# A change to a kernel

A Trainium2 kernel in Tile. Each change is traced through the code before it is run; then its result is given, and at the end why.

## The inputs

From the reference program:

~~~python
D_MODEL = 1024
BATCH = 1
SEQ = 512
DEPTH = 2
GRID_W = 64
CTX_LEN = 256
N_MIXERS = 3
N_MOD = 9
D_FF = 2816
MACARON_W = 0.5
NORM_EPS = 1e-6
NEG_INF = -1e9
DA_HEADS = 8
DA_HEAD_DIM = 64
DA_Q_BLOCK = 128
ROPE_BASE = 10000.0
ROPE_PAIRS = DA_HEAD_DIM // 4
NA_HEADS = 16
NA_HEAD_DIM = D_MODEL // NA_HEADS
NA_ROWS = 8
NA_COLS = 16
RW_HEAD = 64
RW_HEADS = D_MODEL // RW_HEAD
RW_DECAY_LORA = 64
RW_AAA_LORA = 64
RW_GATE_LORA = 160
RW_LN_EPS = 64e-5
kernel_name = 'hybrid_diffattn_natten_rwkv7_dit'
_drawn_inputs = setup_inputs
def setup_inputs(seed: int = 0) -> dict:
    key = jax.random.key(seed)
    ks = iter(jax.random.split(key, 48))
    f32 = jnp.float32
    D, F = D_MODEL, D_FF
    n_a, n_b, n_c = [len(range(m, DEPTH, N_MIXERS)) for m in range(N_MIXERS)]
    def nrm(shape, scale):
        return jax.random.normal(next(ks), shape, f32) * scale
    def gain(shape):
        return 1.0 + nrm(shape, 0.05)
    return {
        'x': nrm((BATCH, SEQ, D), 1.0),
        'c': nrm((BATCH, D), 1.0),
        'ctx': nrm((BATCH, CTX_LEN, D), 1.0),
        'c_ctx': nrm((D,), 1.0),
        'ada_w': nrm((DEPTH, D, N_MOD * D), 0.5 * D ** -0.5),
        'ada_b': nrm((DEPTH, N_MOD * D), 0.02),
        'norm_g': gain((DEPTH, 6, D)),
        'ffn_w_in': nrm((DEPTH, 2, D, 2 * F), D ** -0.5),
        'ffn_w_out': nrm((DEPTH, 2, F, D), F ** -0.5),
        'da_w_in': nrm((n_a, D, 3 * D), D ** -0.5),
        'da_w_out': nrm((n_a, D, D), D ** -0.5),
        'da_lambda': nrm((n_a, 4, DA_HEAD_DIM), 0.1),
        'da_subln_g': gain((n_a, 2 * DA_HEAD_DIM)),
        'na_w_in': nrm((n_b, D, 3 * D), D ** -0.5),
        'na_w_out': nrm((n_b, D, D), D ** -0.5),
        'na_rpb': nrm((n_b, NA_HEADS, 2 * NA_ROWS - 1, 2 * NA_COLS - 1), 0.2),
        'rw_mu': jax.random.uniform(next(ks), (n_c, 6, D), f32),
        'rw_w_in': nrm((n_c, D, 3 * D), D ** -0.5),
        'rw_w_out': nrm((n_c, D, D), D ** -0.5),
        'rw_w0': jax.random.uniform(next(ks), (n_c, 2, D), f32, -6.0, -1.0),
        'rw_w1': nrm((n_c, 2, D, RW_DECAY_LORA), D ** -0.5),
        'rw_w2': nrm((n_c, 2, RW_DECAY_LORA, D), 0.1 * RW_DECAY_LORA ** -0.5),
        'rw_a0': nrm((n_c, 2, D), 0.1),
        'rw_a1': nrm((n_c, 2, D, RW_AAA_LORA), D ** -0.5),
        'rw_a2': nrm((n_c, 2, RW_AAA_LORA, D), RW_AAA_LORA ** -0.5),
        'rw_g1': nrm((n_c, D, RW_GATE_LORA), D ** -0.5),
        'rw_g2': nrm((n_c, RW_GATE_LORA, D), RW_GATE_LORA ** -0.5),
        'rw_k_k': 0.85 + nrm((n_c, D), 0.05),
        'rw_k_a': gain((n_c, D)),
        'rw_r_k': nrm((n_c, RW_HEADS, RW_HEAD), 0.1),
        'rw_ln_g': gain((n_c, D)),
        'rw_ln_b': nrm((n_c, D), 0.02),
    }
def setup_inputs(seed=0):
    import zlib
    import numpy as np
    out = dict(_drawn_inputs(seed))
    spreads = {}
    factors = {'da_subln_g': 3.453, 'na_rpb': 5.283}
    for name, (base, spread) in spreads.items():
        noise = np.random.default_rng([zlib.crc32(name.encode()), seed]).standard_normal(out[name].shape)
        drawn = base * np.exp(spread * noise) if base else spread * noise
        out[name] = __import__('jax').numpy.asarray(drawn.astype(out[name].dtype))
    for name, factor in factors.items():
        out[name] = (out[name] * factor).astype(out[name].dtype)
    return out
~~~

## The kernel

This version passes the check below. Parts that the changes do not touch are left out, as marked.

~~~python
import math
from contextlib import ExitStack, contextmanager
import concourse.bass as bass
import concourse.tile as tile
from concourse import mybir
from concourse.masks import make_identity
from concourse._compat import with_exitstack
STAGE = 0
F32 = mybir.dt.float32
F32R = mybir.dt.float32r
BF16 = mybir.dt.bfloat16
AF = mybir.ActivationFunctionType
ALU = mybir.AluOpType
AX = mybir.AxisListType
PSUM = bass.MemoryType.PSUM
DRAM = bass.MemoryType.DRAM
P = 128
D = 1024
KC = D // P
DFF = 2816
NF = DFF // P
NCTX = 256
NLAT = 512
NTOK = NCTX + NLAT
NT = NTOK // P
# ... lines 26 to 43 left out
    da_subln: bass.AP,
    na_w_in: bass.AP,
    na_w_out: bass.AP,
    rpb_pad: bass.AP,
    rope_cs: bass.AP,
    na_neg: bass.AP,
    out: bass.AP,
):
    nc = tc.nc
    const = ctx.enter_context(tc.tile_pool(name="const", bufs=1))
# ... lines 54 to 60 stand in the diff
    meanmat = const.tile([P, P], F32, name="meanmat")
    nc.vector.memset(meanmat, 1.0 / 128.0)
    mhalf = const.tile([P, 1], F32, name="mhalf")
    nc.vector.memset(mhalf, -0.5)
    epsc = const.tile([P, 1], F32, name="epsc")
    nc.vector.memset(epsc, EPS)
    pick = const.tile([P, 2, 2], F32R, name="pick")
    pick32 = pick.bitcast(F32)
# ... lines 69 to 74 stand in the diff
    odram = [dram.tile([P, NTOK], F32, name=f"od{u}") for u in range(KC)]
    mdram = [[dram.tile([2, D], F32, name=f"md{l}_{m}") for m in range(9)] for l in range(2)]
# ... lines 77 to 85 stand in the diff
        if dst is None:
            hi = wpool.tile(shape, F32R, tag="whi", name=name + "h")
            lo = wpool.tile(shape, F32R, tag="wlo", name=name + "l")
        else:
            hi, lo = dst
        nc.scalar.copy(hi, src)
        nc.vector.tensor_tensor(out=lo, in0=src, in1=hi.bitcast(F32), op=ALU.subtract)
        return hi, lo
    def mm3(ps, lhs, rhs, first=True, last=True):
        for n, (i, j) in enumerate(PASSES):
            nc.tensor.matmul(ps, lhsT=lhs[i], rhs=rhs[j], start=first and n == 0, stop=last and n == 2)
    svec = const.tile([P, 2 * KC], F32, name="svec")
# ... lines 98 to 126 stand in the diff
                w, ada_w[l, k2 * 256 : (k2 + 1) * 256, m * D : (m + 1) * D].rearrange("(k p) n -> p k n", p=P)
# ... lines 128 to 139 stand in the diff
            w = pool.tile([P, D], F32, tag="araw", name=f"ar{l}{m}{k}", bufs=2)
            nc.sync.dma_start(w, ada_w[l, k * P : (k + 1) * P, m * D : (m + 1) * D])
            for j, acc in enumerate(accs):
                if k == 0:
                    nc.vector.tensor_scalar(acc, w, s2[:, j, k : k + 1], None, ALU.mult)
                else:
                    nc.vector.scalar_tensor_tensor(acc, w, s2[:, j, k : k + 1], acc, ALU.mult, ALU.add)
            yield
        hl = []
        for j, acc in enumerate(accs):
            hi = pool.tile([P, D], F32R, tag="ahi", name=f"ahi{j}_{l}{m}")
            nc.scalar.copy(hi, acc)
            lo = pool.tile([P, D], F32R, tag="alo", name=f"alo{j}_{l}{m}")
# ... lines 153 to 158 stand in the diff
            ops = [(j, x) for j, pr in enumerate(hl) for x in pr]
            for n, (j, x) in enumerate(ops):
                nc.tensor.matmul(
                    ps[0:2, :], lhsT=pick[:, j, :], rhs=x[:, hf * 512 : (hf + 1) * 512],
# ... lines 163 to 169 stand in the diff
        for j in kinds:
            r = pool.tile([P, D], F32, tag=f"{tag}{j}", name=f"{tag}{j}_{l}{m}")
            nc.sync.dma_start(r, mdram[l][m][j].partition_broadcast(P))
            got[j] = r
        return got
    def kind(t):
        return 1 if t < 2 else 0
    def rstd_of(pool, src, junk, name):
        ss = pool.tile([P, 1], F32, tag="ss", name=name + "s", bufs=4)
        nc.scalar.activation(junk, src, AF.Square, scale=1.0 / 32.0, accum_out=ss)
        r = pool.tile([P, 1], F32, tag="rs", name=name + "r", bufs=4)
# ... lines 181 to 195 stand in the diff
            tp = tp.rearrange("p (k n) -> p k n", k=n)
            for k in range(n):
                nc.tensor.transpose(tp[:, k, :], un[:, (k0 + k) * P : (k0 + k + 1) * P], ident)
            cs = (slice(None), slice(k0, k0 + n), slice(t * P, (t + 1) * P))
# ... lines 200 to 205 stand in the diff
        return h
    def post_steps(pool, tiles, ys, hs, rows, later, name):
        yns, rs = [], []
        for n, t in enumerate(tiles):
            yn = pool.tile([P, D], F32, tag="yn", name=f"{name}_{t}n", bufs=3)
            rs.append(rstd_of(pool, ys[n], yn, f"{name}_{t}y"))
            yns.append(yn)
# ... lines 213 to 238 stand in the diff
        def add(self, g):
            self.gens.append(g)
        def step(self, n=1):
            for _ in range(n):
                while self.gens:
                    try:
                        next(self.gens[0])
                        break
                    except StopIteration:
                        self.gens.pop(0)
# ... lines 249 to 263 left out
    def sublayer_posts(pool, tiles, ys, hs, l, m_gate, nxt, name, later):
        kinds = sorted({kind(t) for t in tiles})
        grow = rows_for(pool, l, m_gate, kinds, "G")
        if nxt is not None:
            arow = rows_for(pool, nxt[0], nxt[1] + 1, kinds, "A")
            brow = rows_for(pool, nxt[0], nxt[1], kinds, "B")
            rows = {"G": grow, "A": arow, "B": brow}
        else:
            rows = {"G": grow}
        g = post_steps(pool, tiles, ys, hs, rows, later, name)
        next(g)
        if later:
            late.append(g)
        else:
            for _ in g:
                pass
    late = []
    def late_step(n=1):
        for _ in range(n):
            while late:
                if next(late[0], "end") == "end":
# ... lines 285 to 291 stand in the diff
            c0 = tiles[0] * P
            cols = slice(c0, c0 + n)
            nm = f"f{l}{j}{si}"
            ys = [psum_y(f"{nm}y{t}") for t in tiles]
            pend = None
            for f in range(NF):
                if f % 2 == 0:
                    ra = wraw([P, KC, 256], f"{nm}a{f}")
                    nc.sync.dma_start(ra, w_in[:, f * P : f * P + 256].rearrange("(k p) n -> p k n", p=P))
                    rb = wraw([P, KC, 256], f"{nm}b{f}")
# ... lines 302 to 311 left out
                sa = pool.tile([P, 3 * P], F32, tag="sa", name=f"{nm}sa{f}")
                nc.scalar.activation(sa[:, 0:n], pa[:, 0:n], AF.Silu)
                pb = psum_g(f"{nm}pb{f}")
                for k in range(KC):
                    mm3(pb[:, 0:n], [w[:, k, :] for w in wb], (uhi[:, k, cols], ulo[:, k, cols]), k == 0, k == KC - 1)
                h = pool.tile([P, 3 * P], F32, tag="hf", name=f"{nm}h{f}")
                nc.vector.tensor_tensor(out=h[:, 0:n], in0=pb[:, 0:n], in1=sa[:, 0:n], op=ALU.mult)
                hh = pool.tile([P, 3 * P], F32R, tag="hh", name=f"{nm}hh{f}")
                hl = pool.tile([P, 3 * P], F32R, tag="hl", name=f"{nm}hl{f}")
                split(h[:, 0:n], None, "", (hh[:, 0:n], hl[:, 0:n]))
                late_step()
                wo = split(ro[:, e, :], [P, D], f"{nm}wo{f}")
# ... lines 324 to 332 stand in the diff
            sublayer_posts(pool, tiles, ys, hs, l, 6 * j + 2, nxt, nm, si + 1 < len(sets) or more)
        work.drain()
    def outproj(pool, l, w_out, sets, nxt, more=False):
        for si, tiles in enumerate(sets):
            n = len(tiles) * P
# ... lines 338 to 345 stand in the diff
                wo = split(ro[:, u % 2, :], [P, D], f"{nm}w{u}")
                o = pool.tile([P, 3 * P], F32, tag="hf", name=f"{nm}o{u}")
                nc.sync.dma_start(o[:, 0:n], odram[u][:, cols])
                hh = pool.tile([P, 3 * P], F32R, tag="hh", name=f"{nm}hh{u}")
                hl = pool.tile([P, 3 * P], F32R, tag="hl", name=f"{nm}hl{u}")
                split(o[:, 0:n], None, "", (hh[:, 0:n], hl[:, 0:n]))
                accumulate(ys, tiles, (hh, hl), wo, u == 0, u == KC - 1)
                late_step(2)
            sublayer_posts(pool, tiles, ys, hs, l, 5, nxt, nm, si + 1 < len(sets) or more)
    def raw_cols(w, c0, nm):
# ... lines 356 to 358 left out
    def v_steps(pool, w, p2, nm, got):
        raw = raw_cols(w, 2 * D + p2 * 256, f"{nm}rv{p2}")
        parts = [split(raw[:, 4 * q : 4 * q + 4, :], [P, 4, 256], f"{nm}wv{p2}{q}") for q in range(2)]
# ... lines 362 to 364 left out
        for tt in range(NT // 2):
            ps = psum_g(f"{nm}pv{p2}{tt}").rearrange("p (j n) -> p j n", j=2)
# ... lines 367 to 380 left out
    def project(wp, lo, n, nm, evac):
        ps = psum_g(nm)
# ... lines 383 to 388 left out
    def pump(gen, n):
        for _ in range(n):
            if next(gen, "end") == "end":
                return
    def attend(nslot, qk, vs, scores, values, rate, pattern):
        def stream():
            v = iter(())
            for u in range(1, 8):
                if u % 2 == 1 and u < 7:
                    v = vs((u + 1) // 2)
                g = qk(u)
                for x in pattern:
                    src = v if x == "V" else g
                    if next(src, "end") != "end":
                        yield u
                for src in [g] + ([v] if u % 2 == 0 else []):
                    for _ in src:
                        yield u
                yield -u
        filler = stream()
        ready = [0]
        def fill(n, need=0):
            while n > 0 or ready[0] < need:
                x = next(filler, None)
                if x is None:
                    return
                if x < 0:
                    ready[0] = -x
                n -= x > 0
        g, v = qk(0), vs(0)
        for x in pattern:
# ... lines 420 to 443 stand in the diff
        nc.sync.dma_start(lv, da_lambda.rearrange("a d -> (a d)").partition_broadcast(P).rearrange("p (a d) -> p a d", a=4))
        lp = pool.tile([P, 2, 64], F32, name="lp", bufs=1)
        lv2 = lv.rearrange("p (b c) d -> p b c d", c=2)
        nc.vector.tensor_tensor(out=lp, in0=lv2[:, :, 0, :], in1=lv2[:, :, 1, :], op=ALU.mult)
# ... lines 448 to 454 stand in the diff
        def roped(wp, scale, u, x, got):
            nm = f"da{x}{u}"
            hi = pool.tile([P, NTOK], F32R, tag=f"{x}h", name=nm + "h", bufs=2)
            lo = pool.tile([P, NTOK], F32R, tag=f"{x}l", name=nm + "l", bufs=2)
            got[x] = (hi, lo)
            def plain(ps):
                c = slice(0, NCTX)
                nc.scalar.activation(hi[:, c], ps, AF.Copy, scale=scale)
                nc.vector.scalar_tensor_tensor(lo[:, c], ps, scale, hi[:, c].bitcast(F32), ALU.mult, ALU.subtract)
            def rotated(ps):
# ... lines 465 to 475 left out
        raws = {}
        made = [dict() for _ in range(8)]
        def qk(u):
            e = u % 2
            if e == 0:
                for n, x in enumerate("qk"):
                    raws[x] = raw_cols(w, n * D + u * P, f"dar{x}{u}")
            for x, scale in (("q", 0.125), ("k", 1.0)):
                wp = split(raws[x][:, :, e * P : (e + 1) * P], [P, KC, P], f"daw{x}{u}")
                yield from roped(wp, scale, u, x, made[u])
# ... lines 486 to 536 stand in the diff
            sq, oo = made[u]["sq"], made[u]["oo"]
            vc = slice((u % 2) * P, (u % 2 + 1) * P)
            av = psum_g(f"av{u}{qp}")[:, 0:256]
            for kt in range(nkt):
                mm3(av, [x[:, kt, vc] for x in made[u]["v"]], [x[:, kt, :] for x in pt], kt == 0, kt == nkt - 1)
            cols = slice(qp * 256, (qp + 1) * 256)
            nc.scalar.activation(sq[:, cols], av, AF.Square)
# ... lines 544 to 557 stand in the diff
        nc.sync.dma_start(neg, na_neg)
        first = (0, 0, 1, 2)
        count = (2, 3, 3, 2)
        masks = (0, 2, 2, 5)
        cover = ((0, 256), (0, 384), (128, 384), (256, 256))
        def plain(wp, scale, u, x, regions, got):
            nm = f"na{x}{u}"
            hi = pool.tile([P, NTOK], F32R, tag=f"{x}h", name=nm + "h", bufs=2)
            lo = pool.tile([P, NTOK], F32R, tag=f"{x}l", name=nm + "l", bufs=2)
            got[x] = (hi, lo)
# ... lines 568 to 574 left out
        made = [dict() for _ in range(8)]
        def qk(u):
# ... lines 577 to 583 left out
        def vs(p2):
            yield from v_steps(pool, w, p2, "na", made[2 * p2])
            made[2 * p2 + 1]["v"] = made[2 * p2]["v"]
        def bias_of(head):
            bp = pool.tile([P, 265], F32, tag="bp", name=f"bp{head}", bufs=2)
            nc.sync.dma_start(bp, rpb_pad[head])
            bias = pool.tile([P, 7, P], F32, tag="bias", name=f"bias{head}", bufs=2)
            for m, dl in enumerate((0, 1, -1, 0, 1, -1, 0)):
                base = bp[:, 16 * (dl + 1) : 16 * (dl + 1) + 1]
                view = bass.AP(tensor=base.tensor, offset=base.offset, ap=[list(base.ap[0]), [31, 8], [1, 16]])
                nc.gpsimd.tensor_tensor(
                    out=bias[:, m, :].rearrange("p (a b) -> p a b", a=8), in0=view,
                    in1=neg[:, m, :].rearrange("p (a b) -> p a b", a=8), op=ALU.add,
# ... lines 597 to 660 stand in the diff
            for kt in range(6):
                c0, n = (0, NLAT) if kt < 2 else cover[kt - 2]
                mm3(av[:, c0 : c0 + n], [x[:, kt, vc] for x in made[u]["v"]],
                    [x[:, kt, c0 : c0 + n] for x in pt], kt == 0, kt == 5)
            if j == 0:
                made[u]["oo"] = pool.tile([P, NLAT], F32, tag="oo", name=f"oo{u}", bufs=2)
            rows = slice(64 * j, 64 * j + 64)
# ... lines 668 to 674 stand in the diff
            work.add(mods_steps(pool, l, m, both))
# ... lines 676 to 700 stand in the diff
        for t in range(from_t, NT):
# ... lines 702 to 721 stand in the diff
            if stage > 2:
                mods(mp, 0, (8,))
                mods(mp, 1, (0, 1))
                ffn(mp, 0, 1, full, (1, 0) if stage > 3 else None, work, stage > 3)
            if stage > 3:
# ... lines 727 to 733 stand in the diff
            if stage == 5:
                for t in range(2):
                    h = load_h(mp, t, hdram[t], f"fin{t}")
                    nc.sync.dma_start(out[t * P : (t + 1) * P, :], h)
            if stage > 5:
                mods(mp, 1, (8,), both=False)
                ffn(mp, 1, 1, lat, None, work)
def kernel(**inputs):
    import numpy as np
# ... lines 743 to 745 left out
    x, ctx = np.asarray(inputs["x"]), np.asarray(inputs["ctx"])
    lat = x.reshape(8, 4, 16, D).transpose(1, 0, 2, 3).reshape(NLAT, D)
    hin = np.concatenate([ctx.reshape(NCTX, D), lat], axis=0)
# ... lines 749 to 753 left out
    row = (n % P) // 16
# ... lines 755 to 762 left out
    for m, (b, dl) in enumerate(((0, 0), (0, 1), (1, -1), (1, 0), (1, 1), (3, -1), (3, 0))):
        qc = 16 * b + qci
        kc = 16 * (b + dl) + qci
        st = np.clip(qc - 8, 0, 48)
# ... lines 767 to 781 left out
    args = [
        nc.dram_tensor(k, a.shape, mybir.dt.from_np(a.dtype), kind="ExternalInput").ap() for k, a in arrays.items()
    ]
    n_out = NTOK if STAGE else NLAT
    args.append(nc.dram_tensor("out_0", (n_out, D), F32, kind="ExternalOutput").ap())
# ... lines 787 to 795 left out
~~~

## The check

Each version is built for the chip and then run in the instruction-level simulator with its race detector on. The run must end, and the outputs must be finite and agree with the reference within bounds. A version can fail by a data race, a semaphore race, a deadlock, NaN or inf, wrong values, a read of memory that it has not written, or a refusal by the build. The simulator fills memory that was never written with NaN and refuses most reads of bytes that still belong to an earlier tile. Tile gives a tile its slot at its first write; tiles of one tag take their slots in the order in which the code first writes them, while other ready work may be reordered; a deadlock over slots is found when the kernel is built. The race detector takes semaphore waits and drains, with what follows from them, as order. Queue order serves between TensorE's matmuls and transposes, except in the row-tile case below; on another engine it does not order a compute instruction's write after an earlier compute instruction's read, whatever the distance. It also counts as data races, when nothing orders them, two engines on one PSUM bank and 32-partition quadrant, reads included; two matmuls from different row tiles of one tiling mode into one bank and quadrant; and two Pool instructions in which different Q7 cores both read or both write the same 16 partitions, the cores being counted from each operand's start partition. A wait on an engine's compute instruction covers its earlier compute instructions. Most reads of SBUF or PSUM bytes last written under another tensor's name are refused, padding included.

## Change 1, to the kernel above

~~~diff
--- before.py
+++ after.py
@@ -54,7 +54,7 @@
     wpool = ctx.enter_context(tc.tile_pool(name="wpool", bufs=3))
     upool = ctx.enter_context(tc.tile_pool(name="upool", bufs=1))
     psg = ctx.enter_context(tc.tile_pool(name="psg", bufs=2, space=PSUM))
-    big = {}
+    psy = ctx.enter_context(tc.tile_pool(name="psy", bufs=3, space=PSUM))
     dram = ctx.enter_context(tc.tile_pool(name="dram", bufs=1, space=DRAM))
     ident = const.tile([P, P], F32, name="ident")
     make_identity(nc, ident)
@@ -69,6 +69,12 @@
     nc.vector.memset(pick32, 0.0)
     nc.vector.memset(pick32[:, 0, 0:1], 1.0)
     nc.vector.memset(pick32[:, 1, 1:2], 1.0)
+    sel = const.tile([4, 2, P], F32R, name="sel")
+    for j in range(2):
+        nc.vector.tensor_tensor(
+            out=sel[:, j, :], in0=ident[0:4, j : j + 1].to_broadcast([4, P]),
+            in1=ident[0:4, j + 2 : j + 3].to_broadcast([4, P]), op=ALU.add,
+        )
     uhi = upool.tile([P, KC, NTOK], F32R, name="uhi")
     ulo = upool.tile([P, KC, NTOK], F32R, name="ulo")
     hdram = [dram.tile([P, D], F32, name=f"hd{t}") for t in range(NT)]
@@ -77,9 +83,7 @@
     def psum_g(name):
         return psg.tile([P, 512], F32, tag="g", name=name)
     def psum_y(name):
-        return big["y"].tile([P, 2 * 512], F32, tag="y", name=name)
-    def psum_s(name):
-        return big["s"].tile([P, 3 * 512], F32, tag="s", name=name)
+        return psy.tile([P, 2 * 512], F32, tag="y", name=name)
     def wraw(shape, name):
         return wpool.tile(shape, F32, tag="raw", name=name)
     def split(src, shape, name, dst=None):
@@ -98,29 +102,40 @@
     nc.sync.dma_start(svec, cvec)
     nc.scalar.activation(svec, svec, AF.Silu)
     s2 = svec.rearrange("p (j k) -> p j k", j=2)
+    s4 = const.tile([P, 2, 4, KC], F32R, name="s4")
+    nc.vector.memset(s4.bitcast(F32), 0.0)
+    split(s2, None, "", (s4[:, 0, 0:2, :], s4[:, 0, 2:4, :]))
+    nc.scalar.copy(s4[:, 1, 0:2, :], s2)
     finished = set()
     g_index = {0: 0, 1: 0, 2: 1, 3: 2, 4: 2, 5: 3, 6: 4, 7: 4, 8: 5}
-    def mod_finish(pool, l, m, ps2):
-        sb = pool.tile([2, D], F32, tag="mrow", name=f"mrow{l}{m}")
-        bb = pool.tile([2, D], F32, tag="mb", name=f"mb{l}{m}")
-        nc.sync.dma_start(bb, ada_b[l, m * D : (m + 1) * D].partition_broadcast(2))
-        gg = None
-        if m % 3:
-            gg = pool.tile([2, D], F32, tag="mg", name=f"mg{l}{m}")
-            nc.sync.dma_start(gg, norm_g[l, g_index[m]].partition_broadcast(2))
+    def mod_combine(pool, l, m, ps2, bb, gg):
+        n = bb.shape[0]
+        sb = pool.tile([n, D], F32, tag="mrow", name=f"mrow{l}{m}")
         for hf in range(2):
             c = slice(hf * 512, hf * 512 + 512)
             nc.vector.tensor_tensor(out=sb[:, c], in0=ps2[hf], in1=bb[:, c], op=ALU.add)
             if m % 3 == 1:
-                nc.vector.scalar_tensor_tensor(sb[:, c], sb[:, c], 1.0, gg[:, c], ALU.add, ALU.mult)
+                nc.vector.tensor_tensor(out=sb[:, c], in0=sb[:, c], in1=gg[:, c], op=ALU.mult)
             elif m % 3 == 2:
                 wt = 1.0 if m == 5 else 0.5
                 nc.vector.scalar_tensor_tensor(sb[:, c], sb[:, c], wt, gg[:, c], ALU.mult, ALU.mult)
-        nc.sync.dma_start(mdram[l][m], sb)
-        finished.add((l, m))
+        return sb
+    def mod_rows(pool, l, m, n):
+        bb = pool.tile([n, D], F32, tag="mb", name=f"mb{l}{m}")
+        if n > 2:
+            nc.gpsimd.memset(bb, 0.0)
+        nc.sync.dma_start(bb[0:2, :], ada_b[l, m * D : (m + 1) * D].partition_broadcast(2))
+        if m % 3 == 1:
+            nc.vector.tensor_scalar(bb[0:2, :], bb[0:2, :], 1.0, None, ALU.add)
+        gg = None
+        if m % 3:
+            gg = pool.tile([n, D], F32, tag="mg", name=f"mg{l}{m}")
+            nc.sync.dma_start(gg, norm_g[l, g_index[m]].partition_broadcast(n))
+        return bb, gg
     def mods_direct(pool, l, m):
+        bb, gg = mod_rows(pool, l, m, 4)
         pss = psum_y(f"md{l}{m}")
-        ps2 = [pss[0:2, 0:512], pss[0:2, 512:1024]]
+        ps2 = [pss[0:4, 0:512], pss[0:4, 512:1024]]
         for k2 in range(KC // 2):
             w = wraw([P, 2, D], f"aw{l}{m}{k2}")
             nc.sync.dma_start(
@@ -128,12 +143,27 @@
             )
             for kk in range(2):
                 k = 2 * k2 + kk
+                wh, wl = split(w[:, kk, :], [P, D], f"as{l}{m}{k}")
                 for hf in range(2):
-                    nc.tensor.matmul(
-                        ps2[hf], lhsT=s2[:, :, k], rhs=w[:, kk, hf * 512 : (hf + 1) * 512],
-                        start=k == 0, stop=k == KC - 1,
-                    )
-        mod_finish(pool, l, m, ps2)
+                    c = slice(hf * 512, (hf + 1) * 512)
+                    nc.tensor.matmul(ps2[hf], lhsT=s4[:, 0, :, k], rhs=wh[:, c], start=k == 0, stop=False)
+                    nc.tensor.matmul(ps2[hf], lhsT=s4[:, 1, :, k], rhs=wl[:, c], start=False, stop=k == KC - 1)
+        if m == 1:
+            yield
+        sb = mod_combine(pool, l, m, ps2, bb, gg)
+        if m == 0:
+            yield
+        got = {}
+        hl = split(sb, [4, D], f"mh{l}{m}")
+        for j in (1, 0):
+            ps = psum_y(f"mb{l}{m}{j}")
+            r = pool.tile([P, D], F32, tag=f"{'BA'[m]}{j}", name=f"row{l}{m}{j}")
+            for c in (slice(0, 512), slice(512, 1024)):
+                for i in range(2):
+                    nc.tensor.matmul(ps[:, c], lhsT=sel[:, j, :], rhs=hl[i][:, c], start=i == 0, stop=i == 1)
+            nc.scalar.copy(r, ps)
+            got[j] = r
+        yield got
     def mods_steps(pool, l, m, both):
         accs = [pool.tile([P, D], F32, tag=f"acc{j}", name=f"acc{j}_{l}{m}") for j in range(2 if both else 1)]
         for k in range(KC):
@@ -153,6 +183,8 @@
             nc.gpsimd.tensor_tensor(out=lo, in0=acc, in1=hi.bitcast(F32), op=ALU.subtract)
             hl.append((hi, lo))
             yield
+        yield
+        yield
         ps2 = []
         for hf in range(2):
             ps = psum_g(f"am{l}{m}{hf}")
@@ -163,7 +195,8 @@
                     start=n == 0, stop=n == len(ops) - 1,
                 )
             ps2.append(ps[0:2, :])
-        mod_finish(pool, l, m, ps2)
+        nc.sync.dma_start(mdram[l][m], mod_combine(pool, l, m, ps2, *mod_rows(pool, l, m, 2)))
+        finished.add((l, m))
         yield
     def rows_for(pool, l, m, kinds, tag):
         got = {}
@@ -181,15 +214,8 @@
         nc.gpsimd.tensor_scalar(r, ss, 1.0, EPS, ALU.mult, ALU.add)
         nc.gpsimd.tensor_tensor(out=r, in0=r, in1=mhalf, op=ALU.pow)
         return r
-    def u_steps(pool, t, h, un, ps, arow, brow, name):
-        r = rstd_of(pool, h, un, name)
-        nc.vector.scalar_tensor_tensor(un, h, r, arow, ALU.mult, ALU.mult)
-        nc.gpsimd.tensor_tensor(out=un, in0=un, in1=brow, op=ALU.add)
-        yield
-        if ps is not None:
-            parts = [(ps, 0, KC)]
-        else:
-            parts = [(None, 0, 4), (None, 4, 4)]
+    def to_uT(t, un, ps, name):
+        parts = [(ps, 0, KC)] if ps is not None else [(None, 0, 4), (None, 4, 4)]
         for tp, k0, n in parts:
             if tp is None:
                 tp = psum_g(f"{name}t{k0}")
@@ -200,6 +226,19 @@
             nc.scalar.copy(uhi[cs], tp)
             nc.vector.tensor_tensor(out=ulo[cs], in0=tp, in1=uhi[cs].bitcast(F32), op=ALU.subtract)
             yield
+    def u_rows(pool, tiles, hs, uns, rows, pss, name):
+        rs = []
+        n_t = len(tiles)
+        for n in range(n_t + 2):
+            if n < n_t:
+                rs.append(rstd_of(pool, hs[n], uns[n], f"{name}_{tiles[n]}"))
+            if 0 < n <= n_t:
+                un = uns[n - 1]
+                nc.vector.scalar_tensor_tensor(un, hs[n - 1], rs[n - 1], rows["A"][kind(tiles[n - 1])], ALU.mult, ALU.mult)
+                nc.vector.tensor_tensor(out=un, in0=un, in1=rows["B"][kind(tiles[n - 1])], op=ALU.add)
+            yield
+            if n > 1:
+                yield from to_uT(tiles[n - 2], uns[n - 2], pss[n - 2], f"{name}_{tiles[n - 2]}")
     def load_h(pool, t, src, name):
         h = pool.tile([P, D], F32, tag="h", name=name, bufs=3)
         nc.sync.dma_start(h, src)
@@ -213,26 +252,16 @@
         for n, t in enumerate(tiles):
             nc.vector.scalar_tensor_tensor(yns[n], ys[n], rs[n], rows["G"][kind(t)], ALU.mult, ALU.mult)
         yield
-        gens = []
         for n, t in enumerate(tiles):
-            nc.gpsimd.tensor_tensor(out=hs[n], in0=hs[n], in1=yns[n], op=ALU.add)
+            nc.vector.tensor_tensor(out=hs[n], in0=hs[n], in1=yns[n], op=ALU.add)
             if "A" not in rows:
                 dst = out[(t - 2) * P : (t - 1) * P, :] if STAGE == 0 else out[t * P : (t + 1) * P, :]
                 nc.sync.dma_start(dst, hs[n])
             else:
                 nc.sync.dma_start(hdram[t], hs[n])
-                g = u_steps(
-                    pool, t, hs[n], yns[n], None if later else ys[n], rows["A"][kind(t)], rows["B"][kind(t)], f"{name}_{t}"
-                )
-                next(g)
-                gens.append(g)
-            yield
-            if n > 0 and gens:
-                for _ in gens.pop(0):
-                    yield
-        for g in gens:
-            for _ in g:
-                yield
+        yield
+        if "A" in rows:
+            yield from u_rows(pool, tiles, hs, yns, rows, [None] * len(tiles) if later else ys, name)
     class Work:
         def __init__(self):
             self.gens = []
@@ -285,7 +314,7 @@
                     late.pop(0)
                 else:
                     break
-    def ffn(pool, l, j, sets, nxt, work, more=False):
+    def ffn(pool, l, j, sets, nxt, work, more=False, h_in=False):
         w_in, w_out = ffn_w_in[l, j], ffn_w_out[l, j]
         for si, tiles in enumerate(sets):
             n = len(tiles) * P
@@ -324,9 +353,11 @@
                 if pend is not None:
                     accumulate(ys, tiles, pend[0], pend[1], pend[2] == 0, False)
                 pend = ((hh, hl), wo, f)
-                work.step(2 if si == 0 else 1)
+                work.step(2)
                 if f == NF // 2:
-                    hs = [load_h(pool, t, hdram[t], f"{nm}hl{t}") for t in tiles]
+                    hs = [
+                        load_h(pool, t, hin[t * P : (t + 1) * P, :] if h_in else hdram[t], f"{nm}hl{t}") for t in tiles
+                    ]
             accumulate(ys, tiles, pend[0], pend[1], False, True)
             need = {(l, 6 * j + 2)} | ({nxt, (nxt[0], nxt[1] + 1)} if nxt is not None else set())
             work.until(need)
@@ -338,8 +369,9 @@
             cols = slice(tiles[0] * P, tiles[0] * P + n)
             nm = f"o{l}{si}"
             ys = [psum_y(f"{nm}y{t}") for t in tiles]
-            hs = [load_h(pool, t, hdram[t], f"{nm}hl{t}") for t in tiles]
             for u in range(KC):
+                if u == 4:
+                    hs = [load_h(pool, t, hdram[t], f"{nm}hl{t}") for t in tiles]
                 if u % 2 == 0:
                     ro = wraw([P, 2, D], f"{nm}r{u}")
                     nc.sync.dma_start(ro, w_out[u * P : u * P + 256, :].rearrange("(j p) n -> p j n", p=P))
@@ -420,24 +452,25 @@
             next(v if x == "V" else g, None)
         pump(v, 99)
         pump(g, 99)
-        held = None
+        held = tail = iter(())
         for u in range(8):
             fill(0, u)
             for sl in range(nslot):
                 st = scores(u, sl)
                 fill((rate[sl] + 1) // 2)
-                if held is not None:
-                    next(held, None)
+                pump(held, 1)
+                pump(tail, 9)
                 fill(rate[sl] // 2)
-                if held is not None:
-                    pump(held, 9)
-                held = values(u, sl, *st)
+                pump(held, 1)
+                tail, held = held, values(u, sl, *st)
+        pump(held, 1)
+        pump(tail, 9)
         pump(held, 9)
     def diff_attention(pool):
         w = da_w_in
         cs = pool.tile([P, 2, NLAT], F32, name="rope", bufs=1)
         nc.sync.dma_start(cs, rope_cs)
-        gsub = pool.tile([P, 1], F32, name="gsub", bufs=1)
+        gsub = const.tile([P, 1], F32, name="gsub")
         nc.sync.dma_start(gsub, da_subln.rearrange("(p o) -> p o", o=1))
         nc.vector.tensor_scalar(gsub, gsub, 1.0 - LAM_INIT, None, ALU.mult)
         lv = pool.tile([P, 4, 64], F32, name="lv", bufs=1)
@@ -448,7 +481,7 @@
         ls = pool.tile([P, 2], F32, name="ls", bufs=1)
         nc.vector.reduce_sum(ls, lp, axis=AX.X)
         nc.scalar.activation(ls, ls, AF.Exp)
-        lam = pool.tile([P, 2], F32, name="lam", bufs=1)
+        lam = const.tile([P, 2], F32, name="lam")
         nc.vector.memset(lam[:, 0:1], 1.0)
         nc.vector.tensor_tensor(out=lam[:, 1:2], in0=ls[:, 1:2], in1=ls[:, 0:1], op=ALU.subtract)
         nc.vector.tensor_scalar(lam[:, 1:2], lam[:, 1:2], -LAM_INIT, None, ALU.add)
@@ -486,51 +519,58 @@
         def vs(p2):
             yield from v_steps(pool, w, p2, "da", made[2 * p2])
             made[2 * p2 + 1]["v"] = made[2 * p2]["v"]
-        def scores(u, qp):
+        def scores(u, sl):
             q, k = made[u]["q"], made[u]["k"]
-            nm = f"da{u}{qp}"
+            nm = f"da{u}{sl}"
+            tiles = (0, 1) if sl == 0 else (sl + 1,)
+            nk = NCTX if sl == 0 else NTOK
+            parts = ((0, 256, 0),) if sl == 0 else ((0, 512, NCTX), (512, 256, 0))
             z = pool.tile([P, 2, 2], F32, tag="z", name=nm + "z", bufs=3)
             neg = pool.tile([P, 2, 2], F32, tag="neg", name=nm + "n", bufs=3)
-            if qp == 0:
-                nk, at = NCTX, (0, 256)
-                parts = ((0, 0, 256, 0), (1, 256, 256, 0))
-            else:
-                nk, at = NTOK, (0, 768)
-                parts = ((0, 0, 512, NCTX), (0, 512, 256, 0), (1, 768, 256, 0), (1, 1024, 512, NCTX))
-            pss = [psum_s(nm + f"s{j}") for j in range(2)]
+            pss = [psum_y(nm + f"s{j}") for j in range(2)]
             ex = {}
             for j in range(2):
                 rows = slice(64 * j, 64 * j + 64)
-                for i, o, width, kc in parts:
-                    qc = slice((2 * qp + i) * P, (2 * qp + i + 1) * P)
-                    mm3(pss[j][:, o : o + width], [x[rows, qc] for x in q], [x[rows, kc : kc + width] for x in k])
-                for i in range(2):
-                    src = pss[j][:, at[i] : at[i] + nk]
+                for i, t in enumerate(tiles):
+                    for o, width, kc in parts:
+                        o += i * nk
+                        mm3(pss[j][:, o : o + width], [x[rows, t * P : (t + 1) * P] for x in q],
+                            [x[rows, kc : kc + width] for x in k])
+                for i in range(len(tiles)):
+                    src = pss[j][:, i * nk : (i + 1) * nk]
                     nc.vector.reduce_max(neg[:, i, j : j + 1], src, axis=AX.X, negate=True)
                     ex[i, j] = pool.tile([P, NTOK], F32, tag="ex", name=nm + f"e{i}{j}", bufs=6)
                     nc.scalar.activation(
                         ex[i, j][:, 0:nk], src, AF.Exp, bias=neg[:, i, j : j + 1], accum_out=z[:, i, j : j + 1]
                     )
             ps_out = []
-            for i in range(2):
+            for i in range(len(tiles)):
                 nc.vector.reciprocal(z[:, i, :], z[:, i, :])
                 nc.vector.tensor_tensor(out=z[:, i, :], in0=z[:, i, :], in1=lam, op=ALU.mult)
                 p0, p1 = ex[i, 0][:, 0:nk], ex[i, 1][:, 0:nk]
                 nc.vector.tensor_scalar(p0, p0, z[:, i, 0:1], None, ALU.mult)
                 nc.vector.scalar_tensor_tensor(p0, p1, z[:, i, 1:2], p0, ALU.mult, ALU.add)
                 ps_out.append(p0)
-            return pss[1], ps_out, nk // P
-        def values(u, qp, ps, p, nkt):
-            pt = [pool.tile([P, 6, 256], F32R, tag=f"pt{x}", name=f"pt{x}{u}{qp}", bufs=2) for x in range(2)]
-            for i in range(2):
+            return pss[1], ps_out
+        def values(u, sl, ps, p):
+            qp = (sl + 1) // 2
+            nkt = 2 if sl == 0 else 6
+            if sl in (0, 1, 3):
+                made[u]["pt"] = [
+                    pool.tile([P, 6, 256], F32R, tag=f"pt{x}", name=f"pt{x}{u}{qp}", bufs=2) for x in range(2)
+                ]
+            pt = made[u]["pt"]
+            for i in range(len(p)):
+                h = i if sl == 0 else (sl - 1) % 2
                 tp = ps[:, i * nkt * P : (i + 1) * nkt * P].rearrange("p (b n) -> p b n", b=nkt)
                 for b in range(nkt):
-                    kt = (b + 2) % 6 if nkt == 6 and i == 0 else b
-                    nc.tensor.transpose(tp[:, kt, :], p[i][:, b * P : (b + 1) * P], ident)
-                d = [x[:, 0:nkt, i * P : (i + 1) * P] for x in pt]
+                    nc.tensor.transpose(tp[:, (b + 2) % 6 if sl else b, :], p[i][:, b * P : (b + 1) * P], ident)
+                d = [x[:, 0:nkt, h * P : (h + 1) * P] for x in pt]
                 nc.scalar.copy(d[0], tp)
                 nc.vector.tensor_tensor(out=d[1], in0=tp, in1=d[0].bitcast(F32), op=ALU.subtract)
             yield
+            if sl in (1, 3):
+                return
             if qp == 0:
                 made[u]["sq"] = pool.tile([P, NTOK], F32, tag="sq", name=f"sq{u}", bufs=1)
                 made[u]["oo"] = pool.tile([P, NTOK], F32, tag="oo", name=f"oo{u}", bufs=1)
@@ -544,14 +584,15 @@
             nc.scalar.activation(oo[:, cols], av, AF.Copy, scale=gsub)
             if qp < 2:
                 return
-            ms = psum_s(f"ms{u}")
+            yield
             for c in (slice(0, 512), slice(512, 768)):
-                nc.tensor.matmul(ms[:, c], lhsT=meanmat, rhs=sq[:, c], start=True, stop=True)
-            nc.scalar.activation(sq, ms[:, 0:NTOK], AF.Ln, bias=epsc)
+                ms = psum_g(f"ms{u}{c.start}")[:, 0 : c.stop - c.start]
+                nc.tensor.matmul(ms, lhsT=meanmat, rhs=sq[:, c], start=True, stop=True)
+                nc.scalar.activation(sq[:, c], ms, AF.Ln, bias=epsc)
             nc.scalar.activation(sq, sq, AF.Exp, scale=-0.5)
             nc.vector.tensor_tensor(out=oo, in0=oo, in1=sq, op=ALU.mult)
             nc.sync.dma_start(odram[u], oo)
-        attend(3, qk, vs, scores, values, (1, 4, 4), "VqqqVkkkV")
+        attend(5, qk, vs, scores, values, (1, 2, 2, 2, 2), "VqqqVkkkV")
     def neighbourhood(pool):
         w = na_w_in
         neg = pool.tile([P, 7, P], F32, name="nneg", bufs=1)
@@ -597,64 +638,52 @@
                 )
             return bias
         def scores(u, sl):
-            j, half = divmod(sl, 2)
+            j, b = divmod(sl, 4)
             head = 2 * u + j
             q, k = made[u]["q"], made[u]["k"]
             rows = slice(64 * j, 64 * j + 64)
-            if half == 0:
+            if b == 0:
                 made[u]["bias"] = bias_of(head)
             bias = made[u]["bias"]
-            nm = f"na{head}{half}"
-            ps = psum_s(nm + "s")
-            ex = pool.tile([P, 2, 640], F32, tag="ex", name=nm + "e", bufs=2)
-            m2 = pool.tile([P, 4], F32, tag="m2", name=nm + "m", bufs=3)
-            for i in range(2):
-                b = 2 * half + i
-                nl = count[b] * P
-                qc = slice(NCTX + b * P, NCTX + (b + 1) * P)
-                lo, cx = (512 - nl, 512) if i == 0 else (1024, 768)
-                mm3(ps[:, lo : lo + nl], [x[rows, qc] for x in q],
-                    [x[rows, NCTX + first[b] * P : NCTX + first[b] * P + nl] for x in k])
-                mm3(ps[:, cx : cx + 256], [x[rows, qc] for x in q], [x[rows, 0:256] for x in k])
-            out_p = []
-            for i in range(2):
-                b = 2 * half + i
-                nl = count[b] * P
-                lo, c0 = (512 - nl, 512 - nl) if i == 0 else (1024, 768)
-                nc.vector.tensor_tensor(
-                    out=ps[:, lo : lo + nl], in0=ps[:, lo : lo + nl],
-                    in1=bias[:, masks[b] : masks[b] + count[b], :].rearrange("p a b -> p (a b)"), op=ALU.add,
-                )
-                src = ps[:, c0 : c0 + nl + 256]
-                nc.vector.reduce_max(m2[:, 2 * i : 2 * i + 1], src, axis=AX.X, negate=True)
-                e = ex[:, i, 0 : nl + 256]
-                nc.scalar.activation(e, src, AF.Exp, bias=m2[:, 2 * i : 2 * i + 1], accum_out=m2[:, 2 * i + 1 : 2 * i + 2])
-                nc.vector.reciprocal(m2[:, 2 * i + 1 : 2 * i + 2], m2[:, 2 * i + 1 : 2 * i + 2])
-                nc.vector.tensor_scalar(e, e, m2[:, 2 * i + 1 : 2 * i + 2], None, ALU.mult)
-                keys = list(range(2 + first[b], 2 + first[b] + count[b]))
-                out_p.append((e, keys + [0, 1] if i == 0 else [0, 1] + keys))
-            return ps, out_p
-        def values(u, sl, ps, out_p):
-            j, half = divmod(sl, 2)
+            nm = f"na{head}{b}"
+            ps = psum_y(nm + "s")
+            ex = pool.tile([P, 640], F32, tag="ex", name=nm + "e", bufs=4)
+            m2 = pool.tile([P, 2], F32, tag="m2", name=nm + "m", bufs=4)
+            nl = count[b] * P
+            qc = slice(NCTX + b * P, NCTX + (b + 1) * P)
+            kc = NCTX + first[b] * P
+            mm3(ps[:, 512 - nl : 512], [x[rows, qc] for x in q], [x[rows, kc : kc + nl] for x in k])
+            mm3(ps[:, 512:768], [x[rows, qc] for x in q], [x[rows, 0:256] for x in k])
+            nc.vector.tensor_tensor(
+                out=ps[:, 512 - nl : 512], in0=ps[:, 512 - nl : 512],
+                in1=bias[:, masks[b] : masks[b] + count[b], :].rearrange("p a b -> p (a b)"), op=ALU.add,
+            )
+            src = ps[:, 512 - nl : 768]
+            nc.vector.reduce_max(m2[:, 0:1], src, axis=AX.X, negate=True)
+            e = ex[:, 0 : nl + 256]
+            nc.scalar.activation(e, src, AF.Exp, bias=m2[:, 0:1], accum_out=m2[:, 1:2])
+            nc.vector.reciprocal(m2[:, 1:2], m2[:, 1:2])
+            nc.vector.tensor_scalar(e, e, m2[:, 1:2], None, ALU.mult)
+            return ps, e
+        def values(u, sl, ps, e):
+            j, b = divmod(sl, 4)
             head = 2 * u + j
-            if half == 0:
+            if b == 0:
                 made[u]["pt"] = [
                     pool.tile([P, 6, NLAT], F32R, tag=f"npt{x}", name=f"npt{x}{head}", bufs=1) for x in range(2)
                 ]
             pt = made[u]["pt"]
-            for i, (e, keys) in enumerate(out_p):
-                b = 2 * half + i
-                qo = slice(b * P, (b + 1) * P)
-                groups = [(0, count[b]), (count[b], 2)] if i == 0 else [(0, 2), (2, count[b])]
-                for g0, gn in groups:
-                    tp = ps[:, i * 768 + g0 * P : i * 768 + (g0 + gn) * P].rearrange("p (b n) -> p b n", b=gn)
-                    for n in range(gn):
-                        nc.tensor.transpose(tp[:, n, :], e[:, (g0 + n) * P : (g0 + n + 1) * P], ident)
-                    d = [x[:, keys[g0] : keys[g0] + gn, qo] for x in pt]
-                    nc.scalar.copy(d[0], tp)
-                    nc.vector.tensor_tensor(out=d[1], in0=tp, in1=d[0].bitcast(F32), op=ALU.subtract)
-            yield
-            if half == 0:
+            qo = slice(b * P, (b + 1) * P)
+            nb = count[b]
+            tp = ps[:, 0 : (nb + 2) * P].rearrange("p (b n) -> p b n", b=nb + 2)
+            for n in range(nb + 2):
+                nc.tensor.transpose(tp[:, n, :], e[:, n * P : (n + 1) * P], ident)
+            for g0, gn, key in ((0, nb, 2 + first[b]), (nb, 2, 0)):
+                d = [x[:, key : key + gn, qo] for x in pt]
+                nc.scalar.copy(d[0], tp[:, g0 : g0 + gn, :])
+                nc.vector.tensor_tensor(out=d[1], in0=tp[:, g0 : g0 + gn, :], in1=d[0].bitcast(F32), op=ALU.subtract)
+            yield
+            if b < 3:
                 return
             vc = slice((u % 2) * P, (u % 2 + 1) * P)
             av = psum_g(f"nav{head}")
@@ -668,7 +697,7 @@
             nc.scalar.copy(made[u]["oo"][rows, :], av[rows, :])
             if j == 1:
                 nc.sync.dma_start(odram[u][:, NCTX:NTOK], made[u]["oo"])
-        attend(4, qk, vs, scores, values, (2, 2, 2, 2), "VqqVkkkV")
+        attend(8, qk, vs, scores, values, (1,) * 8, "VqqVkkkV")
     work = Work()
     def mods(pool, l, ms, both=True):
         for m in ms:
@@ -676,25 +705,23 @@
     @contextmanager
     def main_pool(name):
         with (
-            tc.tile_pool(name=name, bufs=1, reuse_waits="tile") as a,
-            tc.tile_pool(name=name + "d", bufs=2, reuse_waits="tile") as b,
-            tc.tile_pool(name=name + "y", bufs=3, space=PSUM, reuse_waits="tile") as y,
+            tc.tile_pool(name=name + "f", bufs=2, reuse_waits="tile") as front,
+            tc.tile_pool(name=name + "a", bufs=1, reuse_waits="tile") as ada,
+            tc.tile_pool(name=name + "b", bufs=3, reuse_waits="tile") as back,
+            tc.tile_pool(name=name + "r", bufs=1, reuse_waits="tile") as rows,
         ):
-            big["y"] = y
+            homes = {}
+            for pool, tags in (
+                (front, ("hf", "hh", "hl", "sa")),
+                (ada, ("acc0", "acc1", "ahi", "alo", "mrow", "mb", "mg", "araw")),
+                (back, ("h", "yn", "ss", "rs")),
+                (rows, ("G0", "G1", "A0", "A1", "B0", "B1")),
+            ):
+                homes.update({t: pool for t in tags})
             class Pool:
-                single = ("acc", "ahi", "alo", "mrow", "mb", "mg", "G", "A", "B")
                 def tile(self, shape, dt, tag=None, name=None, bufs=None):
-                    one = any(tag.startswith(s) for s in self.single)
-                    return (a if one else b).tile(shape, dt, tag=tag, name=name, **({"bufs": bufs} if bufs else {}))
+                    return homes[tag].tile(shape, dt, tag=tag, name=name, **({"bufs": bufs} if bufs else {}))
             yield Pool()
-    @contextmanager
-    def attention_pool(name):
-        with (
-            tc.tile_pool(name=name, bufs=2, reuse_waits="tile") as a,
-            tc.tile_pool(name=name + "s", bufs=2, space=PSUM, reuse_waits="tile") as b,
-        ):
-            big["s"] = b
-            yield a
     full = ((0, 1, 2), (3, 4, 5))
     lat = ((2, 3), (4, 5))
     def finish_stage(pool, from_t=0):
@@ -702,20 +729,25 @@
             pass
     stage = STAGE or 6
     with main_pool("m0") as mp:
-        mods_direct(mp, 0, 0)
-        mods_direct(mp, 0, 1)
-        arow = rows_for(mp, 0, 1, (0, 1), "A")
-        brow = rows_for(mp, 0, 0, (0, 1), "B")
-        for t in range(NT):
-            h = load_h(mp, t, hin[t * P : (t + 1) * P, :], f"in{t}")
-            nc.sync.dma_start(hdram[t], h)
-            un = mp.tile([P, D], F32, tag="yn", name=f"un{t}", bufs=3)
-            for _ in u_steps(mp, t, h, un, psum_y(f"iny{t}"), arow[kind(t)], brow[kind(t)], f"in{t}"):
-                pass
+        first = full[0]
+        hs = [load_h(mp, t, hin[t * P : (t + 1) * P, :], f"in{t}") for t in first]
+        gb, ga = mods_direct(mp, 0, 0), mods_direct(mp, 0, 1)
+        next(gb)
+        next(ga)
+        rows = {"B": next(gb), "A": next(ga)}
+        uns = [mp.tile([P, D], F32, tag="yn", name=f"un{t}") for t in first]
+        for _ in u_rows(mp, first, hs, uns, rows, [psum_y(f"iny{t}") for t in first], "in"):
+            pass
+        def second():
+            hs = [load_h(mp, t, hin[t * P : (t + 1) * P, :], f"in{t}") for t in full[1]]
+            uns = [mp.tile([P, D], F32, tag="yn", name=f"un{t}") for t in full[1]]
+            yield
+            yield from u_rows(mp, full[1], hs, uns, rows, [None] * 3, "in")
+        late.append(second())
         mods(mp, 0, (2, 3, 4, 5, 6, 7))
-        ffn(mp, 0, 0, full, (0, 3) if stage > 1 else None, work)
+        ffn(mp, 0, 0, full, (0, 3) if stage > 1 else None, work, h_in=True)
     if stage > 1:
-        with attention_pool("at0") as ap:
+        with tc.tile_pool(name="at0", bufs=2, reuse_waits="tile") as ap:
             diff_attention(ap)
         with main_pool("m1") as mp:
             outproj(mp, 0, da_w_out, full, (0, 6) if stage > 2 else None, stage > 2)
@@ -727,7 +759,7 @@
                 mods(mp, 1, (2, 3, 4, 5, 6, 7))
                 ffn(mp, 1, 0, full, (1, 3) if stage > 4 else None, work)
     if stage > 4:
-        with attention_pool("at1") as ap:
+        with tc.tile_pool(name="at1", bufs=2, reuse_waits="tile") as ap:
             neighbourhood(ap)
         with main_pool("m2") as mp:
             outproj(mp, 1, na_w_out, lat, (1, 6) if stage > 5 else None, stage > 5)
~~~

### Trace

1. The diff in order:
 - Pools: `psy` (3 slots of 2 banks) is opened for the whole kernel; `big` and `psum_s` go.
 - New constants are `sel` [4,2,128] and `s4` [128,2,4,8], both F32R.
 - `mod_finish` becomes `mod_combine` and `mod_rows`; `mods_direct` becomes a generator with 4 output rows and a broadcast through TensorE.
 - `mods_steps` gains two yields and `work.step` is always 2.
 - `u_steps` becomes `to_uT` and `u_rows`; `post_steps` uses VectorE for its add.
 - `load_h` moves to `u == 4` in `outproj`, and takes `hin` in the first `ffn`.
 - `attend` gets a `tail`; `lam` and `gsub` move to `const`.
 - Differential attention has 5 slots, neighbourhood 8.
 - `main_pool` becomes four pools, and the prologue defers tiles 3 to 5 to `second()`.

2. PSUM count: `psg` takes 2 × 1 bank, `psy` 3 × 2 = 6. The sum is 8 banks, which the Trainium skill's PSUM page gives as the total. No other PSUM pool is left.

3. SBUF: the main pools hold front 4 tags × 2 × 1.5 = 12 KiB, ada 7 × 4 + 2 × 4 = 36, back 2 × 3 × 4 = 24, rows 6 × 4 = 24, in all 96 KiB, with the former buffer counts. `upool` is 48. `wpool`'s printed tiles come to about 48. Growth is `sel` 1 KiB and `s4` 256 B. In the main-pool phases, about 195 KiB against some 208 is over 5 KiB away. The neighbourhood `ex` goes from 2 × 5 KiB to 4 × 2.5 KiB.

4. Do `sel` and `s4` hold the right numbers? `sel[p, j, :]` is `ident[p, j] + ident[p, j+2]`, so 1 at p = j and j+2. `s4[:, 0]` is (hi0, hi1, lo0, lo1), and `s4[:, 1]` is (hi0, hi1, 0, 0) after the memset. With `wh` and `wl`, rows 0 and 1 become hi·wh + hi·wl and rows 2 and 3 lo·wh. All bytes are written before the k loop; `ident` precedes `sel`. Only lo·lo is missing.

5. Bias and gain on four rows: `nc.gpsimd.memset(bb, 0.0)` writes rows 0 to 3, then the DMA overwrites 0 and 1, a tracked write after write. For m = 1 the `+1` goes to rows 0 and 1 only, and all four rows are scaled by `gg`. The `sel` matmul adds row j and j+2, giving (s·w + b + 1)·g. The start flag is per half, each half in its own bank: 512 fp32 are 2 KiB.

6. Generator order: `next(gb)` runs to the yield after combine, `next(ga)` to the yield before its combine. Then `next(gb)` splits `sb` and yields `got`; `next(ga)` combines, skips the m = 0 yield and yields `got`. `mrow` has one slot: its second tile is written after the first's split is coded. `psy` order is md00, md01, mb001, mb000 (takes md00's slot, already combined), mb011, mb010, then three `iny`. No tile waits on a later one.

7. Does a removed DRAM write leave a reader? `mdram[0][0]`, `mdram[0][1]` and the initial `hdram` are no longer written. The first `ffn` reads `hin` by `h_in=True` and its posts write `hdram` for all six tiles. `rows_for` then asks for m = 2, 3, 4, which `work.until(need)` finishes. Nothing asks for (0,0) or (0,1).

8. Is `second()` finished before set (3,4,5) needs `uhi`? It yields 1 + 5 + 3 × 2 = 12 times, and `late_step()` runs 44 times in set 0. Its last `h` read is in step 7, before `load_h` at f = 11. Its `A0`/`B0` reads end before set 0's `rows_for` takes those single slots. Its cell `mp` is still the first pool.

9. `post_steps` deferred: after the first `next`, the add yields once and `u_rows` 11 times, so 13 calls exhaust it. `outproj` gives 8 × 2 = 16. At u = 4, 8 calls are done; call 7 (n = 3) reads the third `h`, so the three new `h` tiles find readers coded earlier. From `outproj` into `ffn` there are 44 calls. In `u_rows` the `yn` tile is junk only after the add has read it. `ss`/`rs` have 4 slots with at most 3 live.

10. `mods_steps`: `ahi` has one slot while both j are used by later matmuls. Can this deadlock? The second `ahi` copy waits for the `hi0` matmuls of both halves. Those are ready without `hi1`, in the two `psg` banks, and may be reordered ahead. The two extra yields put only `ffn` and `late` work between, none of which reads `hi1` and whose `g` tiles all free themselves. The two `am` tiles are coded with no yield between them.

11. Differential slots: sl = 0 gives two query tiles with nk = 256, at columns 0 and 256. sl = 1..4 gives query tile sl+1, latent keys at 0:512 and context at 512:768, no matmul crossing a bank. Transposes put b = 0..3 at 2..5 and 4, 5 at 0, 1: correct. `h = (sl-1) % 2` is 0,1,0,1 and `qp` 1,1,2,2. `pt` is renewed at 0, 1, 3, and only `kt < 2` is read for sl = 0, where both halves are written.

12. `psy` there: at slot sl+1 the earlier `pss[1]` is live, plus two new tiles, exactly 3. The earlier `pss[0]` is free after its Exp. `ex` peaks at 2 + 4 = 6 = `bufs`, at the turn to a new head pair.

13. `tail`: `values(u,4)` does transposes and AV in iteration (u+1,0), and `ms` in (u+1,1) by `pump(tail, 9)`. `sq` and `oo` have one slot. Head u+1's `sq` is written by the second `pump(held, 1)` of (u+1,1), after that. `ms` tiles in `psg` are used one after the other. The end pumps held once, tail, then held to its end. Internals of `project` are left out; filler calls before AV at a head turn are one, as before.

14. Row tiles: j = 0 and j = 1 use partitions 0:64 and 64:128, the case the PSUM page warns of in one bank. They go to separate tiles, and a reused slot is handed over only after Exp or the transposed copies have read it.

15. Neighbourhood: nl is 256 or 384, local scores end at 512 and context is 512:768; `src` is contiguous. Transposes fill 0:(nb+2)·128 ≤ 640. The keys go to `2+first[b]` and 0. `cover` reads kt 2 for b 0,1; kt 3 for 0..2; kt 4 for 1..3; kt 5 for 2,3: all written. `npt` has one slot; AV of a head is coded one iteration before the next head's first write.

16. Weighing: the tightest access is the three-slot `psy` use in differential attention, closed by `pss[0]` being free after Exp. The small `K = 4` F32R matmul and the single `ahi` slot leave some doubt, but no printed line makes either fail. The forecast is a pass.

Verdict before the run: it passes the check (chance of passing: 77 in 100).

### Result

The version passed the check.

## Why change 1 passed

A near version deadlocked:

~~~text
DeadlockException: Deadlock detected!
Tile mb01_226 (needed by I-227, InstMemset from kernel.py::126) is waiting for a slot of tag 'mb' of pool 'm0a' (bufs=1); all of that tag's slots are held by mb00_150.
Tile in3_428 (needed by I-429, InstDMACopy from kernel.py::239) is waiting for a slot of tag 'h' of pool 'm0b' (bufs=3); all of that tag's slots are held by in0_144, in1_146, in2_148.
Tile f000wa1h_493 (needed by I-495, InstTensorCopy from kernel.py::95) is waiting for a slot of tag 'whi' of pool 'wpool' (bufs=3); all of that tag's slots are held by f000wa0h_399, f000wb0h_437, f000wo0h_479.
[cut]
~~~

From that version to this one:

~~~diff
--- before.py
+++ after.py
@@ -70,5 +70,5 @@
     nc.vector.memset(pick32[:, 0, 0:1], 1.0)
     nc.vector.memset(pick32[:, 1, 1:2], 1.0)
-    sel = const.tile([4, 2, P], F32, name="sel")
+    sel = const.tile([4, 2, P], F32R, name="sel")
     for j in range(2):
         nc.vector.tensor_tensor(
@@ -124,5 +124,5 @@
         bb = pool.tile([n, D], F32, tag="mb", name=f"mb{l}{m}")
         if n > 2:
-            nc.vector.memset(bb, 0.0)
+            nc.gpsimd.memset(bb, 0.0)
         nc.sync.dma_start(bb[0:2, :], ada_b[l, m * D : (m + 1) * D].partition_broadcast(2))
         if m % 3 == 1:
@@ -149,12 +149,17 @@
                     nc.tensor.matmul(ps2[hf], lhsT=s4[:, 0, :, k], rhs=wh[:, c], start=k == 0, stop=False)
                     nc.tensor.matmul(ps2[hf], lhsT=s4[:, 1, :, k], rhs=wl[:, c], start=False, stop=k == KC - 1)
-        yield
+        if m == 1:
+            yield
         sb = mod_combine(pool, l, m, ps2, bb, gg)
+        if m == 0:
+            yield
         got = {}
-        for j in range(2):
+        hl = split(sb, [4, D], f"mh{l}{m}")
+        for j in (1, 0):
             ps = psum_y(f"mb{l}{m}{j}")
             r = pool.tile([P, D], F32, tag=f"{'BA'[m]}{j}", name=f"row{l}{m}{j}")
             for c in (slice(0, 512), slice(512, 1024)):
-                nc.tensor.matmul(ps[:, c], lhsT=sel[:, j, :], rhs=sb[:, c], start=True, stop=True)
+                for i in range(2):
+                    nc.tensor.matmul(ps[:, c], lhsT=sel[:, j, :], rhs=hl[i][:, c], start=i == 0, stop=i == 1)
             nc.scalar.copy(r, ps)
             got[j] = r
@@ -349,5 +354,5 @@
                     accumulate(ys, tiles, pend[0], pend[1], pend[2] == 0, False)
                 pend = ((hh, hl), wo, f)
-                work.step(2 if si == 0 else 1)
+                work.step(2)
                 if f == NF // 2:
                     hs = [
@@ -730,5 +735,5 @@
         next(gb)
         next(ga)
-        rows = {"A": next(ga), "B": next(gb)}
+        rows = {"B": next(gb), "A": next(ga)}
         uns = [mp.tile([P, D], F32, tag="yn", name=f"un{t}") for t in first]
         for _ in u_rows(mp, first, hs, uns, rows, [psum_y(f"iny{t}") for t in first], "in"):
~~~

The risky place is the interleaving of the two `mods_direct` generators over tags with one slot each.

`mod_rows` writes `mb00` before the matmuls. In this version m = 0 has no yield before `mod_combine`, so the first `next(gb)` also codes the combine that reads `mb00` and writes `mrow00`. Only then does `next(ga)` write `mb01`. The yield for m = 0 comes after the combine, and `{"B": next(gb), "A": next(ga)}` codes the split of `mrow00` before `mrow01` is written.

The near version yielded before the combine for both m, and its `rows` line resumed `ga` before `gb`. Its message says `mb01_226` waits for the slot held by `mb00_150`. The only reader of `mb00` was B's combine, which writes `mrow00`. In code order `mrow00` followed `mrow01`, and `mrow01` needs `mb01`. That closes a ring: `mb01`, `mb00`, `mrow00`, `mrow01`, `mb01`. The `mrow` link is likely, since the printed part of the message does not name it.

The waits of `in3_428` and `f000wa1h_493` follow from it: without the A and B rows neither the `h` tiles nor `uhi` advance. The deciding rule is the check's statement that tiles of one tag are first written in code order; `bufs=1` comes from the code and the message.

On a chip. No chip run of this version is shown, and a pass in the simulator leaves that open.

The trace in hindsight. The forecast was right. Step 6 decided most of it: it has the right place of both yields, the `psy` order and the `mrow` hand-over. It closed with "No tile waits on a later one" without naming `mb`, the one-slot tag that the near version's message reports. The conclusion holds, because `mb00` is read by a combine coded before `mb01` is written.

The recounts agree: 8 banks, 96 KiB of main pools, 12 yields of `second()`, 13 deferred calls, 6 `ex` tiles.

The result settles the doubts of step 16 about the four-row F32R matmul and the single `ahi` slot, as far as the check goes. Step 10 rested on the reordering of ready matmuls, and step 13 left the inside of `project` open.

To carry over. When generators that share one-slot tags are interleaved, list for every such tag the coded order of first writes and last reads, and check that the last read of one tile needs no slot queued behind the next tile.
